# A change to a kernel

A Trainium2 kernel in raw Bass. Each change is traced through the code before it is run; then its result is given, and at the end why.

## The inputs

From the reference program:

~~~python
D_MODEL = 1024
BATCH = 1
SEQ = 512
DEPTH = 1
N_META = 16
BLOCK = 128
META_PAD = BLOCK - N_META
RET_HEADS = 4
RET_DK = D_MODEL // 8
RET_DV = D_MODEL // 4
DIFF_HEADS = 8
DIFF_HD = D_MODEL // 16
DIFF_VD = 2 * DIFF_HD
CONV_WIDTH = D_MODEL
CONV_K = 3
N_BRANCH = 3
BRANCH_W = D_MODEL
D_FF = 4 * D_MODEL
EPS = 1e-6
NEG_INF = -1e30
IN_WIDTHS = (RET_HEADS * RET_DK, RET_HEADS * RET_DK, RET_HEADS * RET_DV, RET_HEADS * RET_DV,
             2 * DIFF_HEADS * DIFF_HD, 2 * DIFF_HEADS * DIFF_HD, DIFF_HEADS * DIFF_VD,
             CONV_WIDTH, CONV_WIDTH, CONV_WIDTH, N_BRANCH * D_MODEL)
D_IN = sum(IN_WIDTHS)
CHUNK = 64
Q_BLOCK = 128
SB_HEADS = 8
SB_HEAD_DIM = 64
GLA_HEADS = 4
GLA_HEAD_DK = 128
GLA_HEAD_DV = 256
GATE_RANK = 16
GATE_TAU = 16.0
D_FF_2 = 2816
CONV_W = 3
N_BRANCHES = 2
SB_WIDTH = SB_HEADS * SB_HEAD_DIM
GLA_K_WIDTH = GLA_HEADS * GLA_HEAD_DK
GLA_V_WIDTH = GLA_HEADS * GLA_HEAD_DV
_drawn_inputs = setup_inputs
def setup_inputs(seed=0):
    out = dict(first_inputs(seed))
    for name, value in second_inputs(seed + 1).items():
        if name != "x":
            out[name + "_2"] = value
    return out
def setup_inputs(seed=0):
    import zlib
    import numpy as np
    out = dict(_drawn_inputs(seed))
    spreads = {}
    factors = {'diff_subln_w': 4.377,
     'gla_head_norm_2': 5.211,
     'norm_mix_post_2': 3.504,
     'norm_ffn_pre_2': 3.202,
     'conv_b_2': 5.115,
     'norm_ffn_post_2': 4.911}
    for name, (base, spread) in spreads.items():
        noise = np.random.default_rng([zlib.crc32(name.encode()), seed]).standard_normal(out[name].shape)
        drawn = base * np.exp(spread * noise) if base else spread * noise
        out[name] = __import__('jax').numpy.asarray(drawn.astype(out[name].dtype))
    for name, factor in factors.items():
        out[name] = (out[name] * factor).astype(out[name].dtype)
    return out
~~~

## The kernel

This version passes the check below. Parts that the changes do not touch are left out, as marked.

~~~python
from contextlib import ExitStack, contextmanager
from functools import partial
import numpy as np
import concourse.bass as bass
from concourse import mybir
F32 = mybir.dt.float32
F32R = mybir.dt.float32r
BF16 = mybir.dt.bfloat16
ALU = mybir.AluOpType
ACT = mybir.ActivationFunctionType
AX = mybir.AxisListType.X
P = 128
D = 1024
KC = D // P
NM = 16
SEQ = 512
T = NM + SEQ
HALF = T // 2
# ... lines 19 to 29 left out
COLS = {}
for _name, _n in (("norm1_w", 8), ("norm2_w", 8), ("final_norm_w", 8), ("diff_subln_w", 1), ("conv_w", 24),
                  ("norm_mix_pre_2", 8), ("gla_head_norm_2", 2), ("norm_mix_post_2", 8), ("norm_ffn_pre_2", 8),
                  ("norm_ffn_post_2", 8), ("conv_w_2", 3 * FT2), ("conv_b_2", FT2), ("b_gk_2", 4)):
# ... lines 34 to 39 stand in the diff
PHASES += [("sb_main", 20), ("sb_proj", 4), ("gla_lr", 1), ("gla_main", 24), ("gla_gates", 8),
           ("gla_proj", 8), ("w_o", 8)]
for _g, _n in enumerate(FFN2_GROUPS):
    PHASES += [(f"glu{_g}up", 2 * _n), (f"glu{_g}down", _n)]
START = {}
for _name, _n in PHASES:
    START[_name] = sum(p[1] for p in PHASES[:len(START)])
NSTRIP = sum(p[1] for p in PHASES)
def pos(base, k=0, i=0, step=2):
    return base + k + step * i, (base + k) // 2 + (step // 2) * i, (base + k) % 2
def flat(ap):
    return ap.rearrange("p a t -> p (a t)")
class Link:
    def __init__(self, eng, sem):
        self.eng, self.sem, self.base, self.n = eng, sem, 0, 0
# ... lines 55 to 60 left out
        before = self.base + self.n
# ... lines 62 to 66 left out
def first_then_loop(eng, count, body):
    body(0)
    with eng.Fori(1, count) as i:
        body(i)
def two(ap):
    return ap.rearrange("p (h t) -> p h t", h=2)
def build(nc, weights, cols, tables, consts, lam_rows, post_rows, x_t, meta2_t, wgk, gla_masks, res_dram,
          mrg_dram, out):
    ctx = ExitStack()
    with ctx:
        def sb(name, shape, dt=F32):
            return ctx.enter_context(nc.sbuf_tensor(name, shape, dt))
        def sem(name):
            return ctx.enter_context(nc.semaphore(name))
        def shared(name, shape):
            with nc.sbuf_tensor(name, shape, F32) as plain:
                pass
            return plain, sb(name + "_r", shape, F32R)
        xh, xl = sb("xh", [P, KC, T], F32R), sb("xl", [P, KC, T], F32R)
        bh, bl = sb("bh", [P, KC, T], F32R), sb("bl", [P, KC, T], F32R)
        wraw = sb("wraw", [P, 2, KC, P])
# ... lines 88 to 95 stand in the diff
        gate, gater = shared("gate", [P, T])
        rsq = sb("rsq", [P, T])
        wfw = sb("wfw", [P, KC])
        cst = sb("cst", [P, 4, P])
        ident, ones, ntri, nones = (cst[:, i, :] for i in range(4))
        col = sb("col", [P, NCOL])
        small = sb("small", [P, 8])
        stat = sb("stat", [P, 32])
        xrows, xrowsr = shared("xrows", [P, 5, T])
        glm = sb("glm", [P, 7, P // 2])
        sbmask = sb("sbmask", [P, 4 * P - 64], BF16)
        identb = sb("identb", [P, P], BF16)
# ... lines 108 to 113 stand in the diff
        SBW = SBA + SBB + SBC
        kkf = flat(kk)
        sbt = [kkf[:, SBW * e:SBW * e + SBW] for e in range(2)]
        sbr = [flat(kkr)[:, SBW * e:SBW * e + SBW] for e in range(2)]
        SBZ = 272 + 400 + 400
        sums = [[flat(r)[:, SBZ * e:SBZ * e + SBZ] for e in range(2)] for r in (xrows, xrowsr)]
# ... lines 120 to 153 left out
        w_loaded = [sem("w_loaded0"), sem("w_loaded1")]
        hi_done, lo_done = sem("hi_done"), sem("lo_done")
        mm_done = sem("mm_done")
        evicted = [sem("evicted0"), sem("evicted1")]
        in_ready, op_ready = sem("in_ready"), sem("op_ready")
# ... lines 159 to 166 left out
        sig_done, rsilu_done, u_scaled = sem("sig_done"), sem("rsilu_done"), sem("u_scaled")
        meta_scaled, meta_hi = sem("meta_scaled"), sem("meta_hi")
        r1_ready, s2_ready, r2_ready = sem("r1_ready"), sem("s2_ready"), sem("r2_ready")
# ... lines 170 to 175 stand in the diff
        centred, rsq_added, rsum_done, r_scaled = (sem(n) for n in ("centred", "rsq_added", "rsum_done", "r_scaled"))
        (dz_ready, ds_ready, dmax_ready, dp_ready, da_ready, dt_ready, dt_copied, do_ready, do_squared, do_summed,
         do_scaled) = (
# ... lines 179 to 186 left out
        const2_in, masks_made, pool_self = sem("const2_in"), sem("masks_made"), sem("pool_self")
# ... lines 188 to 208 left out
        def slot_ap(slot, n):
            return ps[:, 2 * slot, :] if n == SEQ else ps[:, 2 * slot:2 * slot + 2, 0:HALF]
# ... lines 211 to 234 left out
        def last_rows(b):
            return at[0:NM, b + 1, P * (b + 1) - NM:P * (b + 1)] if b < 3 else atm[0:NM, 0:NM]
        def query_blocks(s):
# ... lines 238 to 244 stand in the diff
        DSTRIP = START["diff_qkv"]
        def otile(h, v):
            return (4 + 2 * h + v) % 8
        def levels():
            return [(k, L, 0 if L <= NM // 2 else NM) for k, L in enumerate((64, 32, 16, 8, 4, 2, 1))]
# ... lines 250 to 254 left out
        def chunk(c):
            return (slice(0, NM), NM) if c == 0 else (slice(NM + P * (c - 1), NM + P * c), P)
        def by_token(r, t):
            return flat(r)[:, D * t:D * t + D]
        def by_bank(r, t, h):
            return flat(r)[:, D * t + SEQ * h:D * t + SEQ * h + SEQ]
        post_row, scr_rows = vt[:, 4, :], flat(res)
# ... lines 262 to 267 stand in the diff
        @block.sync
        def _(sp):
            def load(n, slot):
                sp.dma_start(wraw[:, slot], weights[bass.ds(n, 1)].rearrange("a p k n -> p (a k) n"))\
                    .then_inc(w_loaded[slot], 16)
            for q in range(4):
                sp.dma_start(res[:, 2 * q:2 * q + 2], x_t[:, 2 * q:2 * q + 2]).then_inc(x_in[q], 16)
# ... lines 275 to 281 stand in the diff
            if n_strips % 2:
                sp.wait_ge(lo_done, n_strips - 2)
                load(n_strips - 1, 0)
            for t in range(4):
                for h in range(2):
                    if t == 3 and h == 1:
                        continue
                    sp.wait_ge(out_ready[h], t + 1)
                    sp.dma_start(out[:, t, SEQ * h:SEQ * h + SEQ], by_bank(qq, t, h)).then_inc(stored, 16)
            sp.wait_ge(stored, 128)
        @block.scalar
# ... lines 293 to 304 stand in the diff
            def begin(n_half_slot, next_one):
                split_hi(*next_one)
                act.wait_ge(mm_done, n_half_slot[0] + 1)
            def hi_of(dst, src, scale=1.0):
                nc.scalar.activation(dst, src, ACT.Copy, scale=scale).then_inc(hf_hi, 1)
            def root(dst, src, scale, power=-0.5):
                nonlocal n_root
                n_root += 1
                nc.scalar.activation(dst, src, ACT.Ln, bias=small[:, 0:1], scale=scale).then_inc(ln_done, 1)
                act.wait_ge(ln_done, n_root)
                nc.scalar.activation(dst, dst, ACT.Exp, scale=power).then_inc(root_ready, 1)
# ... lines 316 to 321 left out
            for c in range(KC):
                act.wait_ge(x_in[c // 2], 16)
                hi_of(xh[:, c, :], res[:, c, :], wcol("norm1_w", c))
                if c == 0:
                    act.wait_ge(w_loaded[0], 16)
                    nc.scalar.activation(wh[:, 0, 0:2], wraw[:, 0, 0:2], ACT.Copy).then_inc(first_hi, 1)
                if c == 1:
                    nc.scalar.activation(wh[:, 0, 2:KC], wraw[:, 0, 2:KC], ACT.Copy).then_inc(hi_done, 1)
            n_hi += KC
            split_hi(1, 0, 1)
            for c in range(KC):
                nc.scalar.activation(qq[:, c, :], res[:, c, :], ACT.Square).then_inc(row_squared, 1)
# ... lines 334 to 351 left out
            def gates_out(B, n, ahead=False):
                nonlocal n_sig
                table_set(SIGMOID)
                def gate_and_branch(i):
                    p0, p1, p2 = pos(B, 0, i), pos(B, 1, i), pos(B, 2, i)
# ... lines 357 to 359 left out
                    act.wait_ge(evicted[p0[2]], p0[1] + 1)
# ... lines 361 to 363 left out
            def splits(B, count):
                with act.Fori(0, count // 2) as i:
                    for j in range(2):
                        split_hi(*pos(B, j + 1, i))
            def splits_and_root(B, src, n, dst, early=False):
                nonlocal n_sq, n_added
                tok = slice(T - n, T)
                split_hi(*pos(B, 1))
                split_hi(*pos(B, 2))
                for c in range(KC):
                    number, half, slot = pos(B, c)
# ... lines 375 to 391 left out
            def parts_of_rows(B, parts):
                split_hi(*pos(B, 1))
                split_hi(*pos(B, 2))
                for c in range(KC):
                    _, half, slot = pos(B, c)
# ... lines 397 to 441 left out
            for i in range(-3, N_DIFF + 6):
# ... lines 443 to 445 left out
                if 2 <= i < N_DIFF + 2:
# ... lines 447 to 457 left out
                    else:
# ... lines 459 to 461 left out
                        nc.scalar.activation(last_rows(b), ps[0:NM, 5, P - NM:P], ACT.Copy).then_inc(dt_copied, 1)
                if 0 <= i < N_DIFF:
# ... lines 464 to 468 left out
                    for e, (b, off) in enumerate(query_blocks(s)):
                        for m in range(2):
                            k = 2 * e + m
                            p = prob[i % 2][m][:, off:off + NM + P * (b + 1)]
                            last = nc.scalar.activation(p, p, ACT.Exp, bias=stat[:, c + 4 + k:c + 5 + k],
                                                        scale=DHD ** -0.5, accum_out=stat[:, c + 8 + k:c + 9 + k])
                    last.then_inc(dp_ready, 1)
                h, step = divmod(i, 3)
                if step == 1 and 0 <= h < DH:
# ... lines 478 to 480 left out
                    nc.scalar.activation(vt[0:NM, 4, P * h:P * h + P], ps[0:NM, 5, 2 * P:3 * P], ACT.Copy).then_inc(vt_done, 1)
                h, step = divmod(i - 5, 3)
                if step == 0 and 0 <= h < DH:
                    act.wait_ge(do_ready, h + 1)
                    if h >= 2:
                        act.wait_ge(op_ready, 2 * KC + h - 1)
                    nc.scalar.activation(dout[h % 2], ps[:, 6, :], ACT.Copy)
                    nc.scalar.activation(dsq[h % 2], ps[:, 6, :], ACT.Square).then_inc(do_squared, 1)
                    if h == DH - 1:
                        act.dma_start(res[:], x_t).then_inc(res_in, 16)
# ... lines 491 to 502 left out
            for c in range(KC + 1):
                if c < KC:
                    nc.scalar.activation(kk[:, c, NM:T], kk[:, c, NM:T], ACT.Sigmoid).then_inc(dg_ready, 1)
# ... lines 506 to 512 left out
            def ffn_input(c):
                hi_of(bh[:, c, NM:T], res[:, c, NM:T], wcol("norm2_w", c))
                nc.scalar.activation(qq[:, c, NM:T], res[:, c, NM:T], ACT.Square).then_inc(row_squared, 1)
            parts_of_rows(START["w_out"], ffn_input)
            n_hi += KC
# ... lines 518 to 540 stand in the diff
                    act.wait_ge(meta_scaled, 1)
                    nc.scalar.activation(bh[:, :, 0:NM], mscaled.rearrange("p (c t) -> p c t", c=KC), ACT.Copy)\
                        .then_inc(meta_hi, 1)
            def mix_input(c):
                hi_of(bh[:, c, NM:T], res[:, c, NM:T], wfw[:, c:c + 1])
                nc.scalar.activation(qq[:, c, NM:T], res[:, c, NM:T], ACT.Square)
# ... lines 547 to 568 left out
            def stick_hi(p, e):
# ... lines 570 to 572 left out
                nc.scalar.activation(sum2_hi[e], sums[0][e][:, P:272], ACT.Copy).then_inc(shi_done, 1)
# ... lines 574 to 578 left out
            for i in range(-3, 18):
# ... lines 580 to 585 left out
                if s == 0 and 0 <= p < SBP:
# ... lines 587 to 589 left out
                    nc.scalar.activation(vt[:, 4, P * p:P * p + P], ps[:, 6, 0:P], ACT.Copy).then_inc(vt_done, 1)
                if s == 0 and 1 <= p <= SBP:
                    act.wait_ge(so_ready, p)
                    nc.scalar.activation(xh[:, p - 1, NM:T], ps[:, 2, :], ACT.Copy)
                    nc.scalar.activation(xh[:, p - 1, 0:NM], ps[:, 5, 0:NM], ACT.Copy).then_inc(so_hi, 1)
# ... lines 595 to 644 left out
            for i in range(-6, 27):
# ... lines 646 to 652 left out
                if -1 <= i < 15:
                    C = chunk((i + 1) % 4)[1]
# ... lines 655 to 807 left out
        def _(dve):
# ... lines 809 to 811 left out
            def split_lo(n, half, slot):
                dve.wait_ge(hi_done, n + 1)
                nc.vector.tensor_tensor(wl[:, slot], wraw[:, slot], wh[:, slot].bitcast(F32), ALU.subtract)\
                    .then_inc(lo_done, 1)
            def begin(this, next_one):
                split_lo(*next_one)
                dve.wait_ge(mm_done, this[0] + 1)
# ... lines 819 to 1116 left out
            def gated_sum(B, gates, done, n, dst):
                tok = slice(T - n, T)
                for c in range(KC + 1):
                    if c < KC:
                        p0 = pos(B, c)
                        begin(p0, pos(B, c + 1))
                        dve.wait_ge(dg_ready, done + c + 1)
                        nc.vector.tensor_tensor(row(tmp[:, c % 2], n), slot_ap(p0[2], n), row(gates[c], n), ALU.mult)\
                            .then_inc(evicted[p0[2]], 1)
                        dve.wait_ge(evicted[p0[2]], p0[1] + 1)
                        m = mrg[:, c, tok]
                        nc.vector.tensor_tensor(m, m, tmp[:, c % 2, tok], ALU.add).then_inc(mrg_ready, 1)
                    if c:
                        lo_of(dst[1][:, c - 1, tok], mrg[:, c - 1, tok], dst[0][:, c - 1, tok], in_ready, n_hi + c)
# ... lines 1131 to 1171 stand in the diff
                    nc.vector.tensor_tensor(m3, res[:, :, 0:NM],
                                            wcols("norm_mix_pre_2").unsqueeze(2).to_broadcast([P, KC, NM]), ALU.mult)\
                        .then_inc(meta_scaled, 1)
                    dve.wait_ge(meta_hi, 1)
                    link(nc.vector.tensor_tensor(bl[:, :, 0:NM], m3, bh[:, :, 0:NM].bitcast(F32), ALU.subtract))
# ... lines 1177 to 1193 left out
            def sb_evict(j):
                n = SM + j
                dve.wait_ge(mm_done, n + 1)
                src = slot_ap(n % 2, T) if j < 3 else lone_ap(n, T) if j < 16 else wide_ap(n)
                dst = two(sb_target(j))
# ... lines 1199 to 1204 left out
            def sb_evict_half(j, k):
                n = SM + j
                tok = slice(HALF * k, HALF * k + HALF)
# ... lines 1208 to 1211 left out
                else:
                    dve.wait_ge(mm_done, n + 1)
# ... lines 1214 to 1436 left out
            for g, n_g in enumerate(FFN2_GROUPS):
# ... lines 1438 to 1486 left out
                for t in range(4):
                    if t < 3:
                        dve.wait_ge(tile_done, 3 * g + t + 1)
                    else:
                        dve.wait_ge(mm_done, B + n_g)
# ... lines 1492 to 1531 left out
        def _(pe):
            n_sq = n_added = 0
            def strip(p, src, n, chunks=range(KC), ready=None, alone=False, between={},
                      bank=None, free=False):
                number, half, slot = p
                hi, lo = (xh, xl) if src == "x" else (bh, bl)
                pe.wait_ge(lo_done if ready is not None else hi_done, number + 1)
                if not free and not (isinstance(half, int) and half == 0) and not (isinstance(number, int) and number == 2):
                    pe.wait_ge(evicted[slot], half)
                if bank is None:
                    bank = 2 * slot if not alone else number % 2 if n == SEQ else 0
                rows = [(slice(NM, T), ps[:, bank, :])] if n == SEQ else \
                    [(slice(HALF * k, HALF * k + HALF), ps[:, bank + k, 0:HALF]) for k in range(2)]
                passes = ((wh, hi), (wh, lo), (wl, hi))
                steps = [(c, *p) for c in chunks for p in passes] if ready is not None else \
                    [(c, *p) for p in passes for c in chunks]
                for k, (c, w, a) in enumerate(steps):
# ... lines 1549 to 1555 stand in the diff
                    if (k + 1) % 3 == 0 and k // 3 in between:
                        between[k // 3]()
                last.then_inc(mm_done, 1)
            def glu_sums():
                pe.wait_ge(sums_ready, 4)
                for q in range(2):
                    last = nc.tensor.matmul(ps[:, 4 + q, 0:HALF], ones, qq[:, 0, HALF * q:HALF * q + HALF], start=True,
                                            stop=True)
                last.then_inc(sums_done, 1)
            def two_strips(B, ready):
                up, gt = pos(B, 0), pos(B, 1)
                for number, half, slot in (up, gt):
                    pe.wait_ge(lo_done, number + 1)
                    pe.wait_ge(evicted[slot], half)
                def product(p, c, w, a):
                    for k in range(2 if p is up else 1):
                        o, tok = (ps[:, 2 * p[2] + k, 0:HALF], slice(HALF * k, HALF * k + HALF)) if p is up else \
# ... lines 1573 to 1582 left out
                for p in (up, gt):
                    for c in range(KC):
                        pe.wait_ge(in_ready, ready + c + 1)
                        ins = product(p, c, wh, xl)
                    ins.then_inc(mm_done, 1)
            def strips(B, count, src, n, ready=None, chunks=range(KC), between={}):
                lo = 0
                if ready is not None:
                    for j in range(2):
                        strip(pos(B, j), src, n, chunks=chunks, ready=ready if j == 0 else None,
                              between=between if j == 0 else {})
                    lo = 1
                with pe.Fori(lo, count // 2) as i:
                    for j in range(2):
                        strip(pos(B, j, i), src, n, chunks=chunks)
            def strips_and_sums(B, src, n, ready, chunks=range(KC)):
# ... lines 1599 to 1603 left out
                for k, squares in enumerate((hf[:, 0, :], tmp[:, 1, :])):
                    if k == 1:
                        pe.wait_ge(sq_ready, n_sq)
                    for tok, o in ([(slice(NM, T), ps[:, 4, :])] if n == SEQ else
                                   [(slice(HALF * q, HALF * q + HALF), ps[:, 4 + q, 0:HALF]) for q in range(2)]):
                        last = nc.tensor.matmul(o, ones, squares[:, tok], start=(k == 0), stop=(k == 1))
                last.then_inc(sq_used, KC)
            def first_strip():
                for c in range(KC):
                    if c == 0:
                        pe.wait_ge(first_lo, 1)
                    elif c == 2:
                        pe.wait_ge(lo_done, 1)
                    pe.wait_ge(in_ready, c + 1)
                    for w, a in ((wh, xh), (wh, xl), (wl, xh)):
                        for k in range(2):
                            last = nc.tensor.matmul(ps[:, k, 0:HALF], w[:, 0, c, :], a[:, c, HALF * k:HALF * k + HALF],
# ... lines 1621 to 1623 left out
            def first_sums():
                pe.wait_ge(const_in, 16)
                pe.wait_ge(sums_ready, 1)
                for q in range(2):
                    last = nc.tensor.matmul(ps[:, 4 + q, 0:HALF], ones, qq[:, 0, HALF * q:HALF * q + HALF], start=True,
                                            stop=True)
                last.then_inc(sums_done, 1)
            def ffn_sums():
                pe.wait_ge(sums_ready, 2)
                nc.tensor.matmul(ps[:, 4, :], ones, qq[:, 0, NM:T], start=True, stop=True).then_inc(sums_done, 1)
            def mix_sums():
# ... lines 1635 to 1638 left out
                for c in range(KC):
                    last = nc.tensor.matmul(ps[:, 6, 0:NM], ones, msq[:, NM * c:NM * c + NM], start=(c == 0),
# ... lines 1641 to 1647 left out
            for k in range(1, 6):
                strip(pos(B, k), "x", SEQ if k % 3 == 2 else T, between={7: first_sums} if k == 1 else {},
                      bank=6 if k == 2 else None)
# ... lines 1651 to 1763 left out
            for i in range(-3, N_DIFF + 5):
# ... lines 1765 to 1785 left out
                k = n - 2 if alone and i > N_DIFF - 3 else n - 1
                pe.wait_ge(evicted[k % 2], k // 2 + 1)
                strip((n, n // 2, n % 2), "x", SEQ if alone or s == 0 else T, alone=True)
# ... lines 1789 to 1798 stand in the diff
                if p:
                    pe.wait_ge(sw_done, 2 * p)
                else:
# ... lines 1802 to 1818 left out
            def logits(p):
# ... lines 1820 to 1822 left out
                for b, mask, tiles in groups:
                    if b == 1:
                        pe.wait_ge(vt_done, 16 + p + 1)
                    if b == 0 and p:
                        pe.wait_ge(op_ready, 7 * KC + p)
# ... lines 1828 to 1836 left out
            def subtract_sums(p, e, low):
# ... lines 1838 to 1855 left out
                last = add(a[:, 112:SEQ], nones_r, s0)
                if low:
                    last.then_inc(scum_done, 1)
            def strip_by_halves(n, waits, half_sem):
                slot = n % 2
                pe.wait_ge(hi_done, n + 1)
                for k in range(2):
                    pe.wait_ge(*waits[k])
                    for w, a in ((wh, bh), (wh, bl), (wl, bh)):
                        if w is wl and k == 0:
                            pe.wait_ge(lo_done, n + 1)
                        for c in range(KC):
                            last = nc.tensor.matmul(ps[:, k, 0:HALF], w[:, slot, c, :],
# ... lines 1869 to 2045 left out
            def token_major_product(g, n_g, done):
                B = START[f"glu{g}down"]
                passes = ((wh, bh), (wh, bl), (wl, bh))
                if g == 2:
                    _, half, slot = pos(B, 0)
                    pe.wait_ge(evicted[slot], half)
                    for h in range(2):
                        last = nc.tensor.matmul(ps[:, 2 * slot + h, :], xh[:, 0, 0:P], xh[:, 0, NM:T], start=True, stop=True)
                    last.then_inc(banks_opened, 1)
                n_last = 2 if g == len(FFN2_GROUPS) - 1 else 1
                for c in range(n_g - n_last):
                    pe.wait_ge(hi_done, B + c + 1)
                    pe.wait_ge(op_ready, done + c + 1)
                    for pair in ((2, 3), (0, 1)):
# ... lines 2060 to 2068 left out
                        for w, a in passes:
                            if w is wl and pair == (2, 3):
                                pe.wait_ge(lo_done, B + c + 1)
                            last = chunk_products(g, c, n_g, pair, w, a)
                    last.then_inc(mm_done, 1)
                c = n_g - 1
                if n_last == 2:
                    pe.wait_ge(lo_done, B + c)
                    pe.wait_ge(op_ready, done + c)
# ... lines 2078 to 2080 left out
                pe.wait_ge(lo_done, B + n_g)
                pe.wait_ge(op_ready, done + n_g)
                for t in range(4):
                    if n_last == 2:
                        for h in range(2):
                            for k in (c - 1, c) if t > 1 else (c,):
                                for w, a in passes:
                                    last = chunk_products(g, k, n_g, (t,), w, a, (h,))
                            last.then_inc(bank_done, 1)
                    else:
                        for w, a in passes:
                            last = chunk_products(g, c, n_g, (t,), w, a)
                        last.then_inc(tile_done if t < 3 else mm_done, 1)
            done = 8 * KC + SBP
# ... lines 2095 to 2115 left out
        def _(pool):
            for h in range(RH + DH):
                if h == 0:
                    pool.wait_ge(op_ready, KC)
                elif h == RH:
                    pool.wait_ge(op_ready, 2 * KC)
# ... lines 2122 to 2126 left out
            nc.gpsimd.memset(sbmask[:], 0.0).then_inc(pool_self, 1)
            def masked_where(lo, hi, base, step, per_partition, op):
                masked_where.n += 1
                pool.wait_ge(pool_self, masked_where.n)
                m = sbmask[:, lo:hi]
                nc.gpsimd.affine_select(out=m, in_=m, compare_op=op, fill=-1e30, base=base, pattern=[[step, hi - lo]],
                                        channel_multiplier=per_partition).then_inc(pool_self, 1)
            masked_where.n = 0
            for lo, hi, base in ((0, P, 0), (272, 400, 0), (416, 432, 112), (432, 448, 0)):
                masked_where(lo, hi, base, 1, -1, ALU.is_gt)
            masked_where(416, 432, -111, 0, 1, ALU.is_gt)
# ... lines 2138 to 2143 stand in the diff
                    m = 7 * h + k
                    if m >= 2:
                        pool.wait_ge(gx_ready, m - 1)
                    d, s_ = halves(grow[m % 2], L, lo), halves(cums[h % 2], L, lo)
# ... lines 2148 to 2150 left out
                    nc.gpsimd.tensor_tensor(d[:, :, 1, :], s_[:, :, 1, :], mid, ALU.subtract).then_inc(gd_ready, 1)
            for t in range(3):
# ... lines 2153 to 2155 left out
                nc.gpsimd.tensor_tensor(q, q, by_bank(kk, t, 1), ALU.add).then_inc(out_ready[1], 1)
# ... lines 2157 to 2160 left out
def weight_strips(a):
# ... lines 2162 to 2164 left out
    def tiles(w, first, n):
        return strips_of(w, range(first, first + P * n, P))
    def woven(*lists):
# ... lines 2168 to 2170 left out
    for h in range(RH):
        s += tiles(w, rq + P * h, 1) + tiles(w, rk + P * h, 1) + tiles(w, rv + RDV * h, 2)
    s += tiles(w, rg, 8)
    s += woven(tiles(w, gates, 8), tiles(a["w_branch"][0, 0], 0, 8))
    s += woven(tiles(w, dq, 8), tiles(w, dk, 8), tiles(w, dv, 8))
# ... lines 2176 to 2182 stand in the diff
        out[i, :, :x.shape[1]] = x
        out[i, :, x.shape[1]:] = 0
    return out
def second_strips(a, tiles, woven):
# ... lines 2187 to 2198 left out
    first = 0
# ... lines 2200 to 2222 left out
    for name, (_, n) in COLS.items():
# ... lines 2224 to 2233 left out
        "weights": weight_strips(a),
# ... lines 2235 to 2257 left out
~~~

## The check

Each version is built for the chip and then run in the instruction-level simulator with its race detector on. The run must end, and the outputs must be finite and agree with the reference within bounds. A version can fail by a data race, a semaphore race, a deadlock, NaN or inf, wrong values, a read of memory that it has not written, or a refusal by the build. The simulator fills memory that was never written with NaN and refuses most reads of bytes that still belong to an earlier tile.

## Change 1, to the kernel above

~~~diff
--- before.py
+++ after.py
@@ -34,6 +34,8 @@
     COLS[_name] = (sum(n for _, n in COLS.values()), _n)
 NCOL = sum(n for _, n in COLS.values())
 FFN2_GROUPS = (8, 8, 6)
+HALVES_WOVEN, IN_ORDER = (0, 4, 1, 5, 2, 6, 3, 7), tuple(range(KC))
+FF1_ORDER = (HALVES_WOVEN,) * 3 + (IN_ORDER,)
 PHASES = [("conv_in", 24), ("conv_out", 16), ("ret_qkv", 16), ("ret_gate", 8), ("ret_out", 16), ("diff_qkv", 24),
           ("diff_out", 16), ("w_out", 8)]
 PHASES += [(f"ffn{g}{s}", 8) for g in range(4) for s in ("up", "down")]
@@ -88,8 +90,8 @@
         wh, wl = sb("wh", [P, 2, KC, P], F32R), sb("wl", [P, 2, KC, P], F32R)
         qq = sb("qq", [P, KC, T])
         kk, kkr = shared("kk", [P, KC, T])
-        vt = sb("vt", [P, 5, D])
-        mrg = sb("mrg", [P, KC, T])
+        vt, vtr = shared("vt", [P, 5, D])
+        mrg, mrgr = shared("mrg", [P, KC, T])
         res = sb("res", [P, KC, T])
         tmp = sb("tmp", [P, 2, T])
         hf, hfr = shared("hf", [P, 2, T])
@@ -108,6 +110,16 @@
         lrw = sb("lrw", [P, 4 * P])
         lamr = sb("lamr", [P, 4 * DHD])
         ps = ctx.enter_context(nc.psum_tensor("ps", [P, 8, 512], F32))
+        BW, TH = 4 * P, SEQ // 2
+        areas = [flat(r)[:, 0:7 * BW].rearrange("p (b n) -> p b n", b=7) for r in (qq, kk)]
+        A11, A12, A21, A22, S4, S1, S2 = range(7)
+        S3 = A21
+        st_w = ([wh[:, k].rearrange("p k n -> p (k n)") for k in range(2)] + [flat(vtr)[:, 4 * D:5 * D]],
+                [wl[:, k].rearrange("p k n -> p (k n)") for k in range(2)] + [flat(xrowsr)[:, 0:D]])
+        t_raw_row = flat(xrows)[:, D:2 * D]
+        t_parts = [flat(r)[:, 0:4 * D].rearrange("p (c n) -> p c n", c=4) for r in (mrgr, vtr)]
+        T1, T3, T2, T4 = range(4)
+        FIRST, SECOND = slice(NM, NM + TH), slice(NM + TH, T)
         scr = res[:, :, :].rearrange("p c t -> p (c t)")
         SBP = SH // 2
         SBA, SBB, SBC = SEQ, 400, 448
@@ -170,6 +182,10 @@
         ln_done, root_ready = sem("ln_done"), sem("root_ready")
         hf_ready, hf_hi = sem("hf_ready"), sem("hf_hi")
         relu_ready = sem("relu_ready")
+        st_sums, st_hi, st_lo, st_mm, st_copied = (sem(n) for n in ("st_sums", "st_hi", "st_lo", "st_mm", "st_copied"))
+        st_third, st_last, st_open = sem("st_third"), sem("st_last"), sem("st_open")
+        t_made, t_hi, t_lo = sem("t_made"), sem("t_hi"), sem("t_lo")
+        st_in = [[sem(f"st_in{e}{k}") for k in range(2)] for e in range(2)]
         vtr_done, vt_done = sem("vtr_done"), sem("vt_done")
         lam_sums, lam_exps, eps_set = sem("lam_sums"), sem("lam_exps"), sem("eps_set")
         rz_ready, rs_masked, ro_ready, ro_copied = (sem(n) for n in ("rz_ready", "rs_masked", "ro_ready", "ro_copied"))
@@ -238,7 +254,7 @@
             return [(0, 0), (1, NM + P)] if s == 0 else [(s + 1, 0)]
         def turned_tiles(s):
             return [(0, 0), (1, 0), (1, 1)] if s == 0 else [(s + 1, k) for k in range(s + 2)]
-        msq, mscaled = mrg[:, 0, 0:KC * NM], mrg[:, 1, 0:KC * NM]
+        msq, mscaled = (flat(xrows)[:, 2 * D + KC * NM * k:2 * D + KC * NM * (k + 1)] for k in range(2))
         def lone_ap(n, w):
             return ps[:, n % 2, :] if w == SEQ else ps[:, 0:2, 0:HALF]
         N_DIFF = 3 * DH
@@ -262,6 +278,17 @@
         def banks(t):
             return ps[:, 2 * t:2 * t + 2, :].rearrange("p b n -> p (b n)")
         n_strips = NSTRIP
+        ST_GROUPS, ST_PAIRS = 3, 3
+        def st_pairs(g):
+            return [(ST_PAIRS * g + m - 1, START[f"ffn{g}down"] + 2 * m, 2 * m) for m in range(1, 4)]
+        def st_slot(q, b):
+            return (4 * (q % ST_PAIRS) + b + 2) % 3
+        def st_blocks(q, b):
+            first, n = ((A11, 1), (S1, 2), (A12, 2), (A22, 2))[b]
+            return areas[q % 2][:, first:first + n, :].rearrange("p b n -> p (b n)")
+        def st_bank(q, which):
+            z, o = {"x": (4, 0), "e": (4, 1), "b": (5, 0), "a": (5, 1)}[which]
+            return ps[:, z + 2 * (q % 2), TH * o:TH * o + TH]
         N_ROOTS = 1 + RH + DH + 1
         HI_BEFORE_FFN2 = 12 * KC + DH
         block = ctx.enter_context(nc.Block())
@@ -275,7 +302,20 @@
                 if q == 0:
                     load(0, 0)
             load(1, 1)
-            with sp.Fori(1, n_strips // 2) as i:
+            done = 1
+            for g in range(ST_GROUPS):
+                for q, n0, _ in st_pairs(g):
+                    if done < n0 // 2:
+                        with sp.Fori(done, n0 // 2) as i:
+                            for k in range(2):
+                                sp.wait_ge(lo_done, 2 * i + k - 1)
+                                load(2 * i + k, k)
+                    sp.wait_ge(lo_done, n0 - 2)
+                    for k in range(2):
+                        sp.dma_start(areas[q % 2][:, 2 * k:2 * k + 2, :].rearrange("p b n -> p (b n)"),
+                                     weights[n0 + k].rearrange("p k n -> p (k n)")).then_inc(st_in[q % 2][k], 16)
+                    done = n0 // 2 + 1
+            with sp.Fori(done, n_strips // 2) as i:
                 for k in range(2):
                     sp.wait_ge(lo_done, 2 * i + k - 1)
                     load(2 * i + k, k)
@@ -293,12 +333,13 @@
         def _(act):
             link = Link(act, act_self)
             n_hi = n_sq = n_root = n_added = 0
+            n_elsewhere = 0
             def table_set(number):
                 act.add_instruction(mybir.InstLoadActFuncSet(name=nc.get_next_instruction_name(),
                                                              engine=mybir.EngineType.Activation,
                                                              act_func_set_id=number))
             def split_hi(n, half, slot):
-                act.wait_ge(w_loaded[slot], 16 * half + 16)
+                act.wait_ge(w_loaded[slot], 16 * half + (16 - 16 * n_elsewhere))
                 if not (isinstance(n, int) and n < 2):
                     act.wait_ge(mm_done, n - 1)
                 nc.scalar.activation(wh[:, slot], wraw[:, slot], ACT.Copy).then_inc(hi_done, 1)
@@ -518,23 +559,67 @@
             act.dma_start(res[:, :, 0:NM], meta2_t).then_inc(meta_in, 16)
             act.dma_start(glm[:], gla_masks).then_inc(const2_in, 16)
             act.dma_start(lrw[0:NM, :], wgk).then_inc(const2_in, 16)
+            def st_split_hi(q, n0, b):
+                if b < 2:
+                    act.wait_ge(st_in[q % 2][b], 16 * (q // 2) + 16)
+                if b:
+                    act.wait_ge(st_sums, 3 * q + b)
+                if b == 3:
+                    act.wait_ge(st_mm, 5 * q + 1)
+                elif q % ST_PAIRS:
+                    act.wait_ge(*((st_mm, 5 * q - 2), (st_mm, 5 * q), (mm_done, n0))[b])
+                elif b:
+                    act.wait_ge(mm_done, n0 - 2 + b)
+                src = st_blocks(q, b)
+                nc.scalar.activation(st_w[0][st_slot(q, b)][:, 0:src.shape[-1]], src, ACT.Copy)\
+                    .then_inc(hi_done if b % 2 else st_hi, 1)
+            def st_copy(q, src, dst, product, k):
+                act.wait_ge(st_mm, 5 * q + product)
+                if k == 0 and q >= 2:
+                    act.wait_ge(st_last, q - 1)
+                nc.scalar.activation(st_bank(q, dst), st_bank(q, src), ACT.Copy).then_inc(st_copied, 1)
+            def st_down(g):
+                pairs = st_pairs(g)
+                for b in range(3):
+                    st_split_hi(*pairs[0][:2], b)
+                for m, (q, n0, _) in enumerate(pairs):
+                    st_copy(q, "x", "a", 1, 0)
+                    st_split_hi(q, n0, 3)
+                    st_copy(q, "a", "b", 3, 1)
+                    if m + 1 < len(pairs):
+                        for b in range(3):
+                            st_split_hi(*pairs[m + 1][:2], b)
+            act.wait_ge(st_open, 1)
             for g in range(4):
                 B = START[f"ffn{g}up"]
+                woven = g < ST_GROUPS
                 def up_strips(i):
                     for j in range(2):
                         p0, p1 = pos(B, j, i), pos(B, j + 1, i)
                         split_hi(*p1)
-                        if g == 0 and isinstance(i, int) and j == 0:
+                        if g == 0 and i == 0 and j == 0:
                             act.wait_ge(sums_done, 2)
                             root(rsq[:, NM:T], ps[:, 4, :], 1.0 / D, -1.0)
                         act.wait_ge(mm_done, p0[0] + 1)
                         nc.scalar.activation(tmp[:, j, NM:T], slot_ap(p0[2], SEQ), ACT.Relu).then_inc(relu_ready, 1)
                         act.wait_ge(u_scaled, KC * g + 2 * i + j + 1)
-                        hi_of(flat(xh[:, bass.ds(2 * i + j, 1), NM:T]), hf[:, j, NM:T])
-                first_then_loop(act, KC // 2, up_strips)
+                        row_ = xh[:, i + 4 * j, NM:T] if woven else flat(xh[:, bass.ds(2 * i + j, 1), NM:T])
+                        hi_of(row_, hf[:, j, NM:T])
+                    if woven:
+                        if i == 3:
+                            split_hi(*pos(START[f"ffn{g}down"], 1))
+                        act.wait_ge(t_made, 4 * g + i + 1)
+                        nc.scalar.activation(t_parts[0][:, i, :], t_raw_row, ACT.Copy).then_inc(t_hi, 1)
+                if woven:
+                    for i in range(KC // 2):
+                        up_strips(i)
+                else:
+                    first_then_loop(act, KC // 2, up_strips)
                 n_hi += KC
-                if g < 3:
-                    splits(START[f"ffn{g}down"], KC)
+                if woven:
+                    st_down(g)
+                    n_elsewhere += ST_PAIRS
+                    split_hi(*pos(START[f"ffn{g}down"], KC))
                 if g == 2:
                     act.wait_ge(meta_in, 16)
                     nc.scalar.activation(msq.rearrange("p (c t) -> p c t", c=KC), res[:, :, 0:NM], ACT.Square)
@@ -1131,41 +1216,100 @@
             gated_sum(B, [kk[:, c, :] for c in range(KC)], 0, SEQ, (xh, xl))
             n_hi += KC
             n_x += KC
-            def accumulate(B, n=SEQ):
-                with dve.Fori(0, KC // 2) as i:
-                    for j in range(2):
-                        p0 = pos(B, j, i)
-                        begin(p0, pos(B, j + 1, i))
-                        r = flat(res[:, bass.ds(2 * i + j, 1), T - n:T])
-                        nc.vector.tensor_tensor(r, slot_ap(p0[2], n), r, ALU.add).then_inc(evicted[p0[2]], 1)
             dve.wait_ge(res_in, 16)
             finished_rows(START["w_out"], res, lambda d: wcol("norm2_w", d), (bh, bl), (qq,), KC)
             n_hi += KC
             n_x += KC
+            def t_sums(g, i):
+                t = t_raw_row.rearrange("p (s n) -> p s n", s=4)
+                link(nc.vector.tensor_tensor(t[:, 0:2, :], hf[:, :, SECOND], two(hf[:, 0, NM:T]), ALU.subtract))
+                link(nc.vector.tensor_tensor(t[:, T2, :], hf[:, 1, SECOND], t[:, T1, :], ALU.subtract))
+                nc.vector.tensor_tensor(t[:, T4, :], hf[:, 1, FIRST], t[:, T2, :], ALU.subtract).then_inc(t_made, 1)
+            def t_low(g, i):
+                dve.wait_ge(t_hi, 4 * g + i + 1)
+                nc.vector.tensor_tensor(t_parts[1][:, i, :], t_raw_row, t_parts[0][:, i, :].bitcast(F32), ALU.subtract)\
+                    .then_inc(t_lo, 1)
+            def st_split_lo(q, n0, b):
+                dve.wait_ge(*((st_hi, 2 * q + 1), (hi_done, n0 + 1), (st_hi, 2 * q + 2), (hi_done, n0 + 2))[b])
+                src, slot = st_blocks(q, b), st_slot(q, b)
+                n = src.shape[-1]
+                nc.vector.tensor_tensor(st_w[1][slot][:, 0:n], src, st_w[0][slot][:, 0:n].bitcast(F32), ALU.subtract)\
+                    .then_inc(lo_done if b % 2 else st_lo, 1)
+            def st_down(g):
+                B, pairs = START[f"ffn{g}down"], st_pairs(g)
+                for k in range(2):
+                    if k == 0:
+                        split_lo(*pos(B, 1))
+                        t_low(g, 3)
+                    st_split_lo(*pairs[0][:2], k)
+                    p = pos(B, k)
+                    dve.wait_ge(mm_done, p[0] + 1)
+                    nc.vector.tensor_tensor(res[:, k, NM:T], slot_ap(p[2], SEQ), res[:, k, NM:T], ALU.add)\
+                        .then_inc(evicted[p[2]], 1)
+                st_split_lo(*pairs[0][:2], 2)
+                for m, (q, n0, c) in enumerate(pairs):
+                    nxt = pairs[m + 1][:2] if m + 1 < len(pairs) else None
+                    dve.wait_ge(st_mm, 5 * q + 2)
+                    second = res[:, c:c + 2, SECOND]
+                    nc.vector.tensor_tensor(second, st_bank(q, "e").unsqueeze(1).to_broadcast([P, 2, TH]), second, ALU.add)\
+                        .then_inc(evicted[0], 1)
+                    st_split_lo(q, n0, 3)
+                    if nxt:
+                        st_split_lo(*nxt, 0)
+                    dve.wait_ge(st_mm, 5 * q + 4)
+                    nc.vector.tensor_tensor(res[:, c, FIRST], st_bank(q, "x"), res[:, c, FIRST], ALU.add)\
+                        .then_inc(evicted[1], 1)
+                    dve.wait_ge(st_mm, 5 * q + 5)
+                    dve.wait_ge(evicted[0], n0 // 2 + 1)
+                    nc.vector.tensor_tensor(res[:, c + 1, SECOND], st_bank(q, "a"), res[:, c + 1, SECOND], ALU.add)\
+                        .then_inc(st_third, 1)
+                    if nxt:
+                        st_split_lo(*nxt, 1)
+                    else:
+                        split_lo(*pos(B, KC))
+                    dve.wait_ge(mm_done, n0 + 2)
+                    span = NM + TH
+                    r = flat(res)[:, T * c + span:T * c + 3 * span].rearrange("p (h t) -> p h t", h=2)[:, :, 0:TH]
+                    nc.vector.tensor_tensor(r, ps[:, 5 + 2 * (q % 2), :].rearrange("p (h t) -> p h t", h=2), r, ALU.add)\
+                        .then_inc(st_last, 1)
+                    if nxt:
+                        st_split_lo(*nxt, 2)
             for g in range(4):
                 B = START[f"ffn{g}up"]
+                woven = g < ST_GROUPS
                 def up_strips(i):
                     for j in range(2):
                         p0 = pos(B, j, i)
-                        begin(p0, pos(B, j + 1, i))
+                        split_lo(*pos(B, j + 1, i))
+                        if woven and i and j == 0:
+                            t_low(g, i - 1)
+                        dve.wait_ge(mm_done, p0[0] + 1)
                         dve.wait_ge(relu_ready, KC * g + 2 * i + j + 1)
                         dve.wait_ge(op_ready, (3 + g) * KC + 2 * i + j - 1)
                         nc.vector.scalar_tensor_tensor(out=hf[:, j, NM:T], in0=slot_ap(p0[2], SEQ), scalar=0.0,
                                                        in1=tmp[:, j, NM:T], op0=ALU.max, op1=ALU.mult)\
                             .then_inc(evicted[p0[2]], 1)
-                        if g == 0 and isinstance(i, int) and j == 0:
+                        if g == 0 and i == 0 and j == 0:
                             root_made()
                         dve.wait_ge(evicted[p0[2]], p0[1] + 1)
                         nc.vector.tensor_tensor(hf[:, j, NM:T], hf[:, j, NM:T], rsq[:, NM:T], ALU.mult)\
                             .then_inc(u_scaled, 1)
                         dve.wait_ge(u_scaled, KC * g + 2 * i + j + 1)
-                        c = bass.ds(2 * i + j, 1)
+                        if woven and j and i < 3:
+                            t_sums(g, i)
+                        c = bass.ds(i + 4 * j if woven else 2 * i + j, 1)
                         lo_of(flat(xl[:, c, NM:T]), hf[:, j, NM:T], flat(xh[:, c, NM:T]), op_ready,
                               n_hi + 2 * i + j + 1)
-                first_then_loop(dve, KC // 2, up_strips)
+                    if woven and i == 3:
+                        t_sums(g, i)
+                if woven:
+                    for i in range(KC // 2):
+                        up_strips(i)
+                else:
+                    first_then_loop(dve, KC // 2, up_strips)
                 n_hi += KC
-                if g < 3:
-                    accumulate(START[f"ffn{g}down"])
+                if woven:
+                    st_down(g)
                 if g == 2:
                     dve.wait_ge(meta_in, 16)
                     m3 = mscaled.rearrange("p (c t) -> p c t", c=KC)
@@ -1549,7 +1693,7 @@
                     if ready is None and w is wl and c == chunks[0]:
                         pe.wait_ge(lo_done, number + 1)
                     elif ready is not None and w is wh and a is hi:
-                        pe.wait_ge(ready[0], ready[1] + c + 1)
+                        pe.wait_ge(ready[0], ready[1] + chunks.index(c) + 1)
                     for tok, o in rows:
                         last = nc.tensor.matmul(o, w[:, slot, c, :], a[:, c, tok], start=(k == 0),
                                                 stop=(k == len(steps) - 1))
@@ -1789,10 +1933,59 @@
             B = START["diff_out"] + KC
             strips(B, KC, "b", SEQ, ready=(op_ready, 2 * KC))
             strips(START["w_out"], KC, "x", SEQ, ready=(in_ready, KC))
+            def st_product(q, bank, b, block, acts, first=False):
+                k = st_slot(q, b)
+                w_hi, w_lo = (st_w[p][k][:, BW * block:BW * block + BW].rearrange("p (c n) -> p c n", c=4) for p in range(2))
+                for w, a in ((w_hi, acts[0]), (w_hi, acts[1]), (w_lo, acts[0])):
+                    if w is w_lo and block == 0:
+                        n0 = START[f"ffn{q // ST_PAIRS}down"] + 2 * (q % ST_PAIRS) + 2
+                        pe.wait_ge(*((st_lo, 2 * q + 1), (lo_done, n0 + 1), (st_lo, 2 * q + 2), (lo_done, n0 + 2))[b])
+                    for c in range(4):
+                        last = nc.tensor.matmul(st_bank(q, bank), w[:, c, :], a(c), start=(first and c == 0 and w is w_hi
+                                                                                          and a is acts[0]),
+                                                stop=(c == 3 and w is w_lo), skip_group_check=True)
+                return last
+            def quarter(first_chunk, tok):
+                return tuple((lambda c, r=r: r[:, first_chunk + c, tok]) for r in (xh, xl))
+            def t_sum(t):
+                return tuple((lambda c, r=r: r[:, c, TH * t:TH * t + TH]) for r in t_parts)
+            def st_pair(g, q, n0):
+                pe.wait_ge(st_hi, 2 * q + 1)
+                if q >= 2:
+                    pe.wait_ge(evicted[1], (n0 - 4 if q % ST_PAIRS >= 2 else st_pairs(g - 1)[q % ST_PAIRS + 1][1]) // 2 + 1)
+                st_product(q, "x", 0, 0, quarter(0, FIRST), first=True).then_inc(st_mm, 1)
+                pe.wait_ge(hi_done, n0 + 1)
+                pe.wait_ge(t_lo, 4 * g + 4)
+                st_product(q, "e", 1, 0, t_sum(T1)).then_inc(st_mm, 1)
+                pe.wait_ge(st_copied, 2 * q + 1)
+                st_product(q, "a", 1, 1, t_sum(T2)).then_inc(st_mm, 1)
+                pe.wait_ge(st_hi, 2 * q + 2)
+                st_product(q, "x", 2, 0, quarter(4, FIRST)).then_inc(st_mm, 1)
+                pe.wait_ge(st_copied, 2 * q + 2)
+                st_product(q, "a", 2, 1, t_sum(T3)).then_inc(st_mm, 1)
+                pe.wait_ge(hi_done, n0 + 2)
+                st_s4 = st_product_s4(q, n0)
+                st_s4.then_inc(mm_done, 1)
+                pe.wait_ge(st_third, q + 1)
+                st_product(q, "a", 3, 0, t_sum(T4)).then_inc(mm_done, 1)
+            def st_product_s4(q, n0):
+                pe.wait_ge(lo_done, n0 + 2)
+                return st_product(q, "b", 3, 1, quarter(4, SECOND))
+            def open_banks():
+                for z in (5, 7):
+                    last = nc.tensor.matmul(ps[:, z, :], bh[:, 0, NM:NM + P], bh[:, 0, NM:T], start=True, stop=True)
+                last.then_inc(st_open, 1)
             for g in range(4):
                 strips(START[f"ffn{g}up"], KC, "b", SEQ, ready=(in_ready, 2 * KC) if g == 0 else None,
-                       between={5: ffn_sums} if g == 0 else {})
-                strips(START[f"ffn{g}down"], KC, "x", SEQ, ready=(op_ready, (3 + g) * KC))
+                       between={5: ffn_sums, 6: open_banks} if g == 0 else {})
+                B = START[f"ffn{g}down"]
+                if g < ST_GROUPS:
+                    strip(pos(B, 0), "x", SEQ, chunks=HALVES_WOVEN, ready=(op_ready, (3 + g) * KC))
+                    strip(pos(B, 1), "x", SEQ)
+                    for q, n0, _ in st_pairs(g):
+                        st_pair(g, q, n0)
+                else:
+                    strips(B, KC, "x", SEQ, ready=(op_ready, (3 + g) * KC))
             def turn_values_sb(p):
                 n = SM + 3 * p
                 pe.wait_ge(evicted[n % 2], n // 2 + 1)
@@ -2138,6 +2331,19 @@
             pool.wait_ge(const_in, 16)
             pool.wait_ge(pool_self, 6)
             nc.gpsimd.tensor_copy(identb[:], ident).then_inc(masks_made, 1)
+            n_self = 6
+            for g in range(ST_GROUPS):
+                for q, n0, _ in st_pairs(g):
+                    r = areas[q % 2]
+                    for k in range(2):
+                        pool.wait_ge(st_in[q % 2][k], 16 * (q // 2) + 16)
+                    nc.gpsimd.tensor_tensor(r[:, S1, :], r[:, A21, :], r[:, A22, :], ALU.add).then_inc(pool_self, 1)
+                    n_self += 1
+                    pool.wait_ge(pool_self, n_self)
+                    nc.gpsimd.tensor_tensor(r[:, S2, :], r[:, S1, :], r[:, A11, :], ALU.subtract).then_inc(st_sums, 1)
+                    nc.gpsimd.tensor_tensor(r[:, S3, :], r[:, A11, :], r[:, A21, :], ALU.subtract).then_inc(st_sums, 1)
+                    pool.wait_ge(st_sums, 3 * q + 1)
+                    nc.gpsimd.tensor_tensor(r[:, S4, :], r[:, A12, :], r[:, S2, :], ALU.subtract).then_inc(st_sums, 1)
             for h in range(GH):
                 pool.wait_ge(gcum_done, 2 * h + 1)
                 for k, L, lo in levels():
@@ -2176,7 +2382,8 @@
     s += tiles(w, gates + D, 8) + tiles(a["w_branch"][0, 1], 0, 8)
     s += tiles(a["w_out"][0], 0, 8)
     for g in range(4):
-        s += tiles(a["w_up"][0], g * D, 8) + tiles(a["w_down"][0][g * D:g * D + D], 0, 8)
+        up = tiles(a["w_up"][0], g * D, 8)
+        s += [up[c] for c in FF1_ORDER[g]] + tiles(a["w_down"][0][g * D:g * D + D], 0, 8)
     s += second_strips(a, tiles, woven)
     out = np.empty((len(s), P, KC, P), np.float32)
     for i, x in enumerate(s):
~~~

### Trace

1. Hunks in order.
- `FF1_ORDER`: groups 0 to 2 load up strips as chunks 0,4,1,5,….
- `vt` and `mrg` get F32R aliases.
- `areas` lie in `qq`/`kk`; `st_w` has three slots; `t_raw_row` and `t_parts` are new.
- New `st_*` and `t_*` semaphores.
- `msq`/`mscaled` move to `xrows`.
- `st_slot`, `st_blocks`, `st_bank` (banks 4 to 7).
- SP loads six down strips per group into `areas`.
- ACT: `n_elsewhere`, `st_split_hi`, `st_copy`, unrolled up strips.
- DVE: `accumulate` is replaced by `st_down`, `t_sums`, `t_low`.
- PE: `chunks.index`, `st_pair`, `open_banks`.
- Pool forms S1 to S4; the host reorders up strips.

2. Shapes and operands. `areas` take 7·512 = 3584 of 4224 elements per row. In `xrows` (2640), slot 2's low part is 0:1024, `t_raw_row` 1024:2048, `msq`/`mscaled` 2048:2304. `vtr` holds `t_parts[1]` in 0:4096 and slot 2's high part in 4096:5120. The new matmul operands are written under F32R names before PE reads them. Pool touches SBUF only, and each new DVE add has one PSUM input. For g = 3 the tests on `i` short-circuit on `g == 0` or `woven`. No refusal shows.

3. Algebra. Strip 2i+j yields chunk i+4j, matching `xh[:, i + 4 * j]`. With `hf[:,0]` = B11|B12 and `hf[:,1]` = B21|B22: T1 = B12−B11, T3 = B22−B12, T2 = B22−T1, and the stored T4 = B21−T2.
- x = A11·B11 + A12·B21 = C11.
- e = S1·T1 is added to both SECOND halves.
- b = P1 + S2·T2 + S4·B22, which with e gives C12.
- a after product 5 = P1 + S2·T2 + S3·T3, which with e gives C22.
- a + A22·T4 = C21.

The last add uses offsets T·c+272 (chunk c, SECOND) and T·c+544 = T·(c+1)+16 (chunk c+1, FIRST), paired with b and a. The values are right.

4. Written bits. x's `first=True` clears the bits of bank 4 or 6, so e overwrites and the second x product accumulates. `open_banks` sets every column of banks 5 and 7, ACT copies leave bits alone, and the SEQ strips use banks 0 and 2. a and b therefore accumulate on the copies.

5. Counts, with B = `START["ffn0down"]` = 136. `hi_done` and `lo_done` reach 137 and 138 from the plain strips. Pair q=0 (n0=138) gives 139 (b=1) and 140 (b=3), q=1 gives 141 and 142, q=2 gives 143 and 144. `mm_done`, `evicted[0]` and `evicted[1]` gain 2, 1 and 1 per pair, as the removed `accumulate` and strips gave. Three loads per slot are skipped per group, which `n_elsewhere += ST_PAIRS` subtracts. The totals agree.

6. Area reuse. q=0 waits `lo_done` 136, which follows `hi_done` 136 and `mm_done` 134, so `ffn_sums` has finished with `qq`. q=2 waits `lo_done` 140, the last DVE read of q=0's area, itself behind `st_sums` 3. S3 overwrites A21 only after the `pool_self` wait on S1. `st_sums` 3q+b covers each block ACT reads.

7. Slot reuse. Slots for b = 0..3 are 2,0,1,2 (q=0), 0,1,2,0 (q=1), 1,2,0,1 (q=2).
- q=0: b=1 waits `mm_done` 137, b=2 waits 138, b=3 waits `st_mm` 1.
- q=1: b=0 waits `st_mm` 3, b=1 `st_mm` 5, b=2 `mm_done` 140.
- `split_hi(144)` writes slot 0 after `mm_done` 143, past products 4 and 5 of q=2.

Each wait names the slot's last reader or a later product.

8. Is there a cycle? `act.wait_ge(st_open, 1)` needs strip 128 up to step 20, including `sums_ready` 2. The producers of `sums_ready` are left out; the printed ACT squares precede the wait. ACT's b=2 for q=1 needs `mm_done` 140, hence `st_third` 1. DVE reaches that after `st_split_lo(q=1, 0)`, which needs only ACT's b=0, issued earlier. No cycle appears.

9. `t_raw_row` and `hf`. `t_low(g, i-1)` waits `t_hi`, which follows `t_made`, before the next `hf` write. DVE's own `u_scaled` wait lies between `t_low` and the next `t_sums`. PE waits `t_lo` 4g+4 before any T product. `st_copy` into a waits `st_last` q−1, and x of q ≥ 2 waits `evicted[1]` of pair q−2. The byte-level hazards close.

10. Bank 4 at q=0. x is `ps[:, 4, 0:256]` and e is `ps[:, 4, 256:512]`, on all 128 partitions. `st_copy(q, "x", "a", 1, 0)` waits only `st_mm` 1 and then reads x on ACT. After incrementing `st_mm` to 1, PE waits `hi_done` 139 and `t_lo` 4, then writes e. `hi_done` 139 comes from `st_split_hi` b=1, which ACT issues before the copy. The `lo_done` 139 wait inside the product descends from the same split. `pe.wait_ge(st_copied, 2 * q + 1)` stands after the e product. Does anything separate ACT's read from PE's twelve matmuls into bank 4? No semaphore lies between them in either direction. The Trainium skill, "PSUM — Partial Sum Buffer", states that two engines on one bank and quadrant collide even at disjoint columns, and that guarding must go by bank. This pair is an unordered bank conflict.

11. The same pattern recurs.
- DVE reads e after `st_mm` 2. PE's product 4 writes x in bank 4 after `st_copied` 1 and `st_hi` 2, its last pass also after `st_lo` 2. DVE makes `st_lo` 2 before the e read, and `evicted[0]` is not awaited. DVE's e read is also unordered with ACT's x read.
- DVE reads a in bank 5 after `st_mm` 5, while `st_product_s4` writes b in bank 5. `pe.wait_ge(st_third, q + 1)` comes only after that product.

12. Weighing. Counts, slots, written bits and algebra close, and no refusal or deadlock shows in the printed lines. The bank overlaps of steps 10 and 11 lack an ordering on every schedule and repeat for all nine pairs. The first met is ACT's copy of x against PE's e product in bank 4 at q=0. The bytes are disjoint, so a detector that compares only addresses would let the version through, which leaves a real chance of a pass. The check counts a bank conflict as a data race, and that is the expected first failure.

Verdict before the run: it fails with a data race (chance of passing: 36 in 100).

### Result

The version failed with a data race.

~~~text
PsumBankConflict: PSUM bank conflict (core 0): Activation READ(ps) and the earlier PE WRITE(ps) both use PSUM bank 4, partitions 0-31, and nothing orders them: the earlier instruction is PE instruction #4784 and engine Activation is only synchronized with PE instructions through #4772.
Prior Instruction I-10801 :  PE Matmult out=[dt.float32@ps_set+2304:[[4096, 128], [1, 256]]] in=[dt.float32r@mrg_r_set+3072:[[4224, 128], [1, 256]], dt.float32r@wl_set+384:[[2048, 128], [1, 128]]] start_tensor_calc=False stop_tensor_calc=True tile_size=(128, 128) tile_position=(0, 0)  update:S[st_mm]++1
Current Instruction I-1205 : ACT Activation wait:S[st_mm]>=1 out=[dt.float32@ps_set+2816:[[4096, 128], [1, 256]]] in=[dt.float32@ps_set+2048:[[4096, 128], [1, 256]], 0, 1, 0] func=ActivationFunctionType.Copy  update:S[st_copied]++1
~~~

## Trying a fix

Steps 10 and 11 found this fault. Instruction I-10801 is the e product in bank 4 at +2304, I-1205 the ACT copy of x from +2048, released by `st_mm` 1. The repair tried here gives e its own cleared bank and places `st_third` before the S4 product.

~~~diff
--- before.py
+++ after.py
@@ -288,5 +288,5 @@
             return areas[q % 2][:, first:first + n, :].rearrange("p b n -> p (b n)")
         def st_bank(q, which):
-            z, o = {"x": (4, 0), "e": (4, 1), "b": (5, 0), "a": (5, 1)}[which]
+            z, o = {"x": (4, 0), "e": (1, 0), "b": (5, 0), "a": (5, 1)}[which]
             return ps[:, z + 2 * (q % 2), TH * o:TH * o + TH]
         N_ROOTS = 1 + RH + DH + 1
@@ -1957,5 +1957,5 @@
                 pe.wait_ge(hi_done, n0 + 1)
                 pe.wait_ge(t_lo, 4 * g + 4)
-                st_product(q, "e", 1, 0, t_sum(T1)).then_inc(st_mm, 1)
+                st_product(q, "e", 1, 0, t_sum(T1), first=True).then_inc(st_mm, 1)
                 pe.wait_ge(st_copied, 2 * q + 1)
                 st_product(q, "a", 1, 1, t_sum(T2)).then_inc(st_mm, 1)
@@ -1965,7 +1965,7 @@
                 st_product(q, "a", 2, 1, t_sum(T3)).then_inc(st_mm, 1)
                 pe.wait_ge(hi_done, n0 + 2)
+                pe.wait_ge(st_third, q + 1)
                 st_s4 = st_product_s4(q, n0)
                 st_s4.then_inc(mm_done, 1)
-                pe.wait_ge(st_third, q + 1)
                 st_product(q, "a", 3, 0, t_sum(T4)).then_inc(mm_done, 1)
             def st_product_s4(q, n0):
~~~

Banks 1 and 3 are idle while SEQ strips use 0 and 2, and `evicted[1]` of pair q-2 follows its e read, so reuse is ordered. `first=True` replaces the clearing that x gave e. The earlier `st_third` wait closes no cycle, because DVE needs only `st_mm` 5q+5 and ACT's splits for it. The remaining risk is a fault hidden behind the first, above all in left-out users of these banks or buffers. Chance of passing: 77 in 100.

The patched version passed the check.

The run confirms that the patched order and banks pass at all nine pairs; the patched version was not run on a chip. The patch cures the fault: e has bank 1 or 3, and the S4 product follows `st_third`. It gives up overlap of that product with DVE's a read. No run tested any of its three hunks alone. "DVE needs only `st_mm` 5q+5 and ACT's splits" is false: `dve.wait_ge(evicted[0], n0 // 2 + 1)` also precedes the add, met by DVE's own e add.

## Why change 1 failed

The rule is in the Trainium skill, "PSUM — Partial Sum Buffer": two engines on one bank and quadrant collide even at disjoint columns. Before the change, each down strip had its slot's bank to itself: DVE read it after `mm_done`, and PE came back to it after `evicted[slot]`. A chip would raise `PSUM_COLLISION` when two such accesses overlap, and the read can return wrong data.

The trace in hindsight. Step 10 decided it. The result settles step 12's doubt: the detector compares banks, not only addresses. Step 8 rested on the left-out producers of `sums_ready`, and step 5's totals on left-out waits; the failing run reached q=0 without a hang, and the run of the patched version ended. The failing run did not report the second faults of step 11. The patched version has none of them: e no longer shares a bank with x, and a and b still share one, but the S4 product now waits for DVE's read of a.

To carry over. When a raw Bass change puts two results into one PSUM bank and quadrant, list every PE write and every ACT or DVE access there, and check that semaphores order every two accesses made by different engines, reads against reads included; disjoint columns do not separate them.
